# A change to a kernel

A Trainium2 kernel in raw Bass. Each change is traced through the code before it is run; then its result is given, and at the end why.

## The inputs

From the reference program:

~~~python
D_MODEL = 1024
BATCH = 1
SEQ = 512
DEPTH = 1
CHUNK = 64
Q_BLOCK = 128
HEAD_DIM = 64
N_HEADS_SPARSE = 8
N_HEADS_SB = 8
W_SPARSE = N_HEADS_SPARSE * HEAD_DIM
W_SB = N_HEADS_SB * HEAD_DIM
N_IDX_HEADS = 8
IDX_DIM = 64
INDEX_TOPK = 256
N_BUCKETS = 32
MAX_DISTANCE = 128
D_FF = -(-8 * D_MODEL // (3 * 256)) * 256
RMS_EPS = 1e-6
IN_SIZES = (W_SPARSE, W_SPARSE, W_SPARSE,
            N_IDX_HEADS * IDX_DIM, IDX_DIM, N_IDX_HEADS,
            W_SB, W_SB, W_SB,
            D_MODEL, D_MODEL)
IN_WIDTH = sum(IN_SIZES)
kernel_name = 'hybrid_dsa_stickbreaking_block'
_drawn_inputs = setup_inputs
def setup_inputs(seed: int = 0) -> dict:
    key = jax.random.key(seed)
    ks = jax.random.split(key, 16)
    f32 = jnp.float32
    def w(k, shape, fan_in):
        return jax.random.normal(k, shape, f32) * fan_in ** -0.5
    def gain(k):
        return 1.0 + 0.05 * jax.random.normal(k, (DEPTH, D_MODEL), f32)
    return {
        'x': jax.random.normal(ks[0], (BATCH, SEQ, D_MODEL), f32),
        'w_in': w(ks[1], (DEPTH, D_MODEL, IN_WIDTH), D_MODEL),
        'w_branch_sparse': w(ks[2], (DEPTH, W_SPARSE, D_MODEL), W_SPARSE),
        'w_branch_sb': w(ks[3], (DEPTH, W_SB, D_MODEL), W_SB),
        'w_out': w(ks[4], (DEPTH, D_MODEL, D_MODEL), D_MODEL),
        'w_gate_up': w(ks[5], (DEPTH, D_MODEL, 2 * D_FF), D_MODEL),
        'w_down': w(ks[6], (DEPTH, D_FF, D_MODEL), D_FF),
        'g_pre_mix': gain(ks[7]),
        'g_post_mix': gain(ks[8]),
        'g_pre_ffn': gain(ks[9]),
        'g_post_ffn': gain(ks[10]),
        'rel_bias': 0.5 * jax.random.normal(ks[11], (N_BUCKETS, N_HEADS_SPARSE), f32),
    }
def setup_inputs(seed=0):
    import zlib
    import numpy as np
    out = dict(_drawn_inputs(seed))
    spreads = {}
    factors = {}
    for name, (base, spread) in spreads.items():
        noise = np.random.default_rng([zlib.crc32(name.encode()), seed]).standard_normal(out[name].shape)
        drawn = base * np.exp(spread * noise) if base else spread * noise
        out[name] = __import__('jax').numpy.asarray(drawn.astype(out[name].dtype))
    for name, factor in factors.items():
        out[name] = (out[name] * factor).astype(out[name].dtype)
    return out
~~~

## The kernel

This version passes the check below. Parts that the changes do not touch are left out, as marked.

~~~python
import math
from contextlib import ExitStack
import numpy as np
import concourse.bass as bass
from concourse import mybir
F32 = mybir.dt.float32
F32R = mybir.dt.float32r
ACT = mybir.ActivationFunctionType
ALU = mybir.AluOpType
P = 128
D, S = 1024, 512
KC = D // P
TB = S // P
HD = 64
HEADS = 8
PAIRS = HEADS // 2
CHUNK = 64
TOPK = min(256, S // 4)
FF = -(-8 * D // (3 * 256)) * 256
# ... lines 20 to 25 stand in the diff
COL_QB = COL_KI + HD + HEADS
COL_KB, COL_VB = COL_QB + W, COL_QB + 2 * W
COL_GA = COL_QB + 3 * W
COL_GB = COL_GA + D
KW = HD + HEADS
# ... lines 31 to 36 left out
T_GA = T_QKA + 2 * PAIRS
T_GB = T_GA + KC
# ... lines 39 to 45 stand in the diff
ALL = 2 * HEADS
FILL = T_BR - T_FILL
GATES = T_GA - T_FILL
READ = PAIRS + 2
LAST = 4
# ... lines 51 to 57 left out
SHARE = 256
def fill_range(i, part):
    first = FIRST_FILL + i * sum(STEPS) + sum(STEPS[:part])
# ... lines 61 to 63 left out
def t5_bucket(rel):
    half = BUCKETS // 2
# ... lines 66 to 81 left out
def build(nc, first, gain_cols, first_kw, x, w_in, w_branch_sparse, w_branch_sb, w_out, w_gate_up, w_down,
          g_pre_mix, g_post_mix, g_pre_ffn, g_post_ffn, rel_bias, out):
    ctx = ExitStack()
    def sem(name):
        return ctx.enter_context(nc.semaphore(name))
    top = [0]
    def sb(name, cols, dt=F32, rows=P):
        shape = [rows] + (list(cols) if isinstance(cols, (list, tuple)) else [cols])
        t = nc.alloc_sbuf_tensor_at(name, shape, dt, offset=base + top[0])
        top[0] += -(-int(np.prod(shape[1:])) * 4 // 32) * 32
        return t
    base = -(-nc.sbuf_base // 512) * 512
    h_hi, h_lo = sb("h_hi", [KC, S], F32R), sb("h_lo", [KC, S], F32R)
    raw = sb("raw", [4, 1024])
    w_hi_at = top[0]
    w_hi, w_lo = sb("w_hi", [2, 1024], F32R), sb("w_lo", [2, 1024], F32R)
    ident = sb("ident", P)
    rel_in_rows = sb("rel_in_rows", HEADS, rows=BUCKETS)
    sumsq, var, std, rstd = (sb(n, 4 * TB + 1) for n in ("sumsq", "var", "std", "rstd"))
# ... lines 101 to 104 left out
    rel_far = sb("rel_far", 1, rows=HEADS)
    g_cols = sb("g_cols", KC)
    eps = sb("eps", 1)
    top[0] = zone1 = -(-top[0] // 512) * 512
# ... lines 109 to 113 left out
    zone2 = top[0]
# ... lines 115 to 123 left out
    end = top[0]
    top[0] = zone2
# ... lines 126 to 131 left out
    top[0] = zone2
    wi_t = sb("wi_t", S)
    r_row = sb("r_row", S)
    top[0] = ki_at
    x_square = sb("x_square", D)
    top[0] = w_hi_at
    warm, ones = sb("warm", P), sb("ones", P, F32R)
    r_hi, r_lo = sb("r_hi", TB, F32R), sb("r_lo", TB)
    top[0] = w_hi_at + 4 * D
    kw_raw = sb("kw_raw", [KC, KW])
    top[0] = w_hi_at + 4 * 2 * D
    wq_raw = sb("wq_raw", [RING, S])
    assert top[0] <= w_hi_at + 4 * 4 * D
    top[0] = zone2 - 4 * TRI
    kw_hi, kw_lo = sb("kw_hi", [KC, KW], F32R), sb("kw_lo", [KC, KW], F32R)
    assert top[0] <= zone2
    top[0] = zone1
# ... lines 149 to 152 left out
    top[0] = after_xg
    wv_hi, wv_lo = sb("wv_hi", [LAST, 1024], F32R), sb("wv_lo", [LAST, 1024], F32R)
    top[0] = heads_out
    wq_hi, wq_lo = sb("wq_hi", [KC, S], F32R), sb("wq_lo", [KC, S], F32R)
    top[0] = heads_out
    relu_buf = sb("relu_buf", [2, TRI])
    top[0] = heads_out
    keep_buf = sb("keep_buf", TRI)
    top[0] = heads_out + 4 * KC * S
    ends = sb("ends", TRI)
    top[0] = zone1
    wo_hi, wo_lo = sb("wo_hi", [LAST, D], F32R), sb("wo_lo", [LAST, D], F32R)
    wu_hi, wu_lo = sb("wu_hi", [2, D], F32R), sb("wu_lo", [2, D], F32R)
    top[0] = zone1
# ... lines 167 to 181 stand in the diff
    def bank(b, cols=512):
        return ps[:, b, 0:cols]
# ... lines 184 to 190 left out
    f_dram = nc.dram_tensor("f_dram", (HEADS, 384), F32, kind="Internal").ap()
    f_copies = nc.dram_tensor("f_copies", (HEADS, P, 384), F32, kind="Internal").ap()
# ... lines 193 to 204 stand in the diff
        "xg_hi_done", "xg_lo_done", "wq_hi_early_done", "wq_hi_done", "wq_lo_done")
    chunk_done, qi_rest_done = sems("chunk_done", "qi_rest_done")
    g_mix_in, g_ffn_in, g_out_in, wsb_in = sems("g_mix_in", "g_ffn_in", "g_out_in", "wsb_in")
    f_out, stored, toep_in = sem("f_out"), sem("stored"), sems("toep_in0", "toep_in1")
    raw_in, w_hi_done, w_lo_done, tile_done = sems("raw_in", "w_hi_done", "w_lo_done", "tile_done")
# ... lines 210 to 222 stand in the diff
    round_max, round_replaced, mask_done, far_masked = sems("round_max", "round_replaced", "mask_done", "far_masked")
    v_done, va_kept, vb_kept = sems("v_done", "va_kept", "vb_kept")
    qk_hi_done, q_lo_done, k_lo_done = sems("qk_hi_done", "q_lo_done", "k_lo_done")
    v_hi_done, v_lo_done, scores_done = sems("v_hi_done", "v_lo_done", "scores_done")
    out_done, o_hi_done, o_lo_done = sems("out_done", "o_hi_done", "o_lo_done")
    att_rest_done, att_out_done = sems("att_rest_done", "att_out_done")
    ends_done, keep_done, beta_done, scan_done = sems("ends_done", "keep_done", "beta_done", "scan_done")
    a_hi_done, a_lo_done = sems("a_hi_done", "a_lo_done")
    bias_mask_done, logits_done, neg_max_done, exp_done = sems("bias_mask_done", "logits_done", "neg_max_done", "exp_done")
    p_inv_done, probs_done, probs_turned = sems("p_inv_done", "probs_done", "probs_turned")
# ... lines 233 to 238 stand in the diff
    wup = w_gate_up[0].rearrange("(c p) n -> p c n", p=P)
    wbr = [w_branch_sparse[0].rearrange("(c p) n -> p c n", p=P),
           w_branch_sb[0].rearrange("(c p) n -> p c n", p=P)]
    block = ctx.enter_context(nc.Block())
    def at(i, n=1):
        return bass.ds(i, n)
    @block.sync
    def _(sp):
# ... lines 247 to 265 left out
        def pair(d, j, src, first=None):
            if not isinstance(d, int) or d >= 2:
                sp.wait_ge(w_lo_done, (d - 1) * 2)
            if not isinstance(d, int) or d >= 1:
                sp.wait_ge(raw_in, d * 32)
            if first:
                first(d, j)
            for u in range(2):
                dst, s = src(raw[:, at((d % 2) * 2 + u), :], j, u)
                sp.dma_start(dst, s).then_inc(raw_in, 16)
        def cols(w, first, step_j, step_u):
            def src(dst, j, u):
                return dst.rearrange("p o (c n) -> p (o c) n", c=KC), w[:, :, at(first + j * step_j + u * step_u, P)]
            return src
        def loop(first_tile, n, src):
            with sp.Fori(0, n) as j:
                pair(j + first_tile // 2, j, src)
        heads_b = cols(win, COL_QB, P, W)
        pair(T_QKB // 2, 0, heads_b)
        def v_rows(dst, j, u):
            d2 = dst.rearrange("p o (s n) -> p (o s) n", s=2)
            rows = w_in[0][at((2 * j + u) * P, P), :]
# ... lines 288 to 334 left out
        def rows(w):
            def src(dst, j, u):
                return dst.rearrange("p o n -> p (o n)"), w[at((2 * j + u) * P, P), :]
            return src
        for j in range(KC // 2):
            pair(T_OUT // 2 + j, j, rows(w_out[0]))
            if j < 2:
                sp.wait_ge(m_lo_done, 1)
                for t in (2 * j, 2 * j + 1):
                    sp.dma_start(x1[:, t, :], x_rows[:, t, :]).then_inc(x1_in[t], 16)
            if j == 2:
# ... lines 346 to 357 stand in the diff
        for n in range(2):
            sp.wait_ge(y_done[1], 2 + n)
            if n:
                sp.wait_ge(y_done[0], 3)
            half = slice(n * 512, (n + 1) * 512)
# ... lines 363 to 365 left out
    def _(pe):
        mm = nc.tensor.matmul
# ... lines 368 to 370 left out
        def chunk_mms(acc, slot, c, first, last, a_hi_, a_lo_, hi=w_hi, lo=w_lo):
# ... lines 372 to 376 left out
        def proj_part(acc, slot, c0, c1, hi=w_hi, lo=w_lo):
# ... lines 378 to 380 left out
        def proj_blocks(i, t0, t1):
            hi, lo = (w_hi, w_lo) if i < 2 else (wu_hi, wu_lo)
# ... lines 383 to 386 left out
        def token_block(t, slot, act_hi_, act_lo_, first, last, hi=w_hi, lo=w_lo):
# ... lines 388 to 392 left out
        def token_tile(slot, act_hi_, act_lo_, first, last, order=range(TB), before=None, signal=None,
                       hi=w_hi, lo=w_lo):
            for i, t in enumerate(order):
                if before:
                    before(i)
                ins = token_block(t, slot, act_hi_, act_lo_, first, last, hi, lo)
                if signal is not None and i < TB - 1:
                    ins.then_inc(signal, 1)
            return ins
# ... lines 402 to 408 left out
        def block_by_block(end, hi, lo, acts, ready, before=None, lead=LAST, blocks=TB):
# ... lines 410 to 427 left out
        def first_part(tile, u, t0, t1):
            if t0 == 0:
                weights(tile + u)
            pe.wait_ge(h_lo_done, t1)
# ... lines 432 to 438 stand in the diff
            for j in range(PAIRS):
                if first and j == PAIRS // 2:
                    pe.wait_ge(wq_hi_early_done, 1)
                ins = mm(bank(j), w[:, c, j * P:(j + 1) * P], act[:, c, :], start=first, stop=last)
# ... lines 443 to 449 stand in the diff
                mm(bank(7), ones[:, :], diag_lo, start=False, stop=True).then_inc(r_spread, 1)
# ... lines 451 to 468 left out
        for c in range(KC):
            acc = ps[0:KW, 6, :]
# ... lines 471 to 474 left out
        def indexer_scores(h):
# ... lines 476 to 487 left out
            for b in (3, 2, 1):
                n, rows = (b + 1) * P, slice(b * P, (b + 1) * P)
# ... lines 490 to 617 left out
        for c in range(KC // 2):
            pe.wait_ge(m_lo_done, c + 1)
            weights(T_OUT + c)
            token_tile(c % 2, m_hi[:, c, :], m_lo[:, c, :], c == 0, False,
                       order=(0, 2, 1, 3) if c == 0 else range(TB),
                       before=out_banks if c == 0 else None).then_inc(tile_done, 1)
# ... lines 624 to 634 left out
        def up(j):
            for u in range(2):
                for g in range(2):
                    weights(T_UP + 4 * j + 2 * u + g)
# ... lines 639 to 659 stand in the diff
                down(j * 2 + u, u, False)
        block_by_block(T_END, wd_hi, wd_lo, [(h_hi[:, i, :], h_lo[:, i, :]) for i in range(LAST)],
                       lambda i: activations(FC - LAST + i), lead=2, blocks=TB - 1)
        block_in_halves(TB - 1, wd_hi, wd_lo, [(h_hi[:, i, :], h_lo[:, i, :]) for i in range(LAST)])
# ... lines 664 to 674 stand in the diff
        def split_qk(i):
            g, h = i // 2, i % 2
            r = slice(HD * h, HD * h + HD)
# ... lines 678 to 692 left out
        def square(k, t, src, dst):
            run(dst, src, ACT.Square, accum_out=sumsq[:, k * TB + t:k * TB + t + 1]).then_inc(squared[k], 1)
# ... lines 695 to 723 left out
        sc.sem_inc(acc_free, PAIRS)
        sc.wait_ge(g_cols_in, 16)
        round_x(0)
# ... lines 727 to 733 stand in the diff
        for c in range(TB + 1, KC):
            round_x(c)
# ... lines 736 to 756 left out
        def split_value(c):
            hi, _, slot = value_slot(c)
# ... lines 759 to 842 left out
        def gate(slot):
# ... lines 844 to 881 left out
        split(T_OUT // 2 + 1, 1)
        for c in range(KC // 2, KC):
            sc.wait_ge(raw_in, (T_OUT + c) // 2 * 32 + 32)
            sc.wait_ge(m_lo_done, KC)
# ... lines 886 to 897 stand in the diff
        nc.scalar.preload_act_table(ACT.Sqrt)
        def square_out(t):
            square_sum(1, t, T_OUT + KC, 0)
# ... lines 901 to 921 left out
        second_norm(2)
        second_norm(3)
# ... lines 924 to 938 stand in the diff
            run(w_hi[:, u, :], raw[:, (T_UP + u) % 4, :], ACT.Copy).then_inc(w_hi_done, 1)
            if u == 0:
# ... lines 941 to 954 stand in the diff
            c = FC - LAST + i
            sc.wait_ge(raw_in, (T_DOWN + c) // 2 * 32 + 32)
            run(wd_hi[:, i, :], raw[:, (T_DOWN + c) % 4, :], ACT.Copy).then_inc(w_hi_done, 1)
# ... lines 958 to 964 stand in the diff
                sc.wait_ge(block_done, 2 * (TB - 1) + 1)
            else:
                sc.wait_ge(tile_done, T_END - LAST + 1)
            k = 4 * TB - 1 + n
            run(silu[:, n, :], bank(2 * TB - 2 + n), ACT.Square, accum_out=sumsq[:, k:k + 1]).then_inc(squared[3], 1)
        k = 4 * TB - 1
        sc.wait_ge(half_var, 1)
        sc.wait_ge(squared[3], TB + 1)
# ... lines 973 to 979 stand in the diff
        sub = ALU.subtract
        nc.gpsimd.memset(ones[:, :].bitcast(F32), 1.0).then_inc(const, 1)
        nc.gpsimd.memset(ident[:, :], 0.0).then_inc(const_gp, 1)
# ... lines 983 to 991 stand in the diff
            gp.wait_ge(w_lo_done, tiles)
            gp.wait_ge(q_lo_done, i + 2)
            gp.wait_ge(qk_hi_done, 3 * i + 1)
            nc.gpsimd.tensor_tensor(q_lo[r, h, :], proj[r, 2 * g, :], q_twice[r, h, :], sub).then_inc(q_lo_done, 1)
# ... lines 996 to 1031 left out
        def bias_part(first_run, end_run):
            for b, first, last in runs[first_run:end_run]:
                ins = nc.gpsimd.tensor_scalar(f_bias[:, first:last], rel_t[:, b:b + 1].to_broadcast([HEADS, last - first]),
                                              1.0, None, ALU.mult)
            return ins
# ... lines 1037 to 1043 stand in the diff
        gp.wait_ge(wq_lo_done, KC)
        nc.gpsimd.tensor_tensor(kw_lo[:, :, :], kw_raw[:, :, :], kw_hi[:, :, :], sub).then_inc(kw_lo_done, 1)
# ... lines 1046 to 1054 left out
        def split_value(c):
            hi, lo, slot = value_slot(c)
# ... lines 1057 to 1085 left out
        def split_fill(k):
            hi, lo, slot = fill_slot(k)
# ... lines 1088 to 1098 left out
        for i in range(ALL):
            first, end = fill_range(i, 0)
# ... lines 1101 to 1125 left out
        split(T_UP // 2, 0)
        split(T_UP // 2, 1)
        for u in range(2):
            gp.wait_ge(w_hi_done, T_UP + u + 3)
# ... lines 1130 to 1138 stand in the diff
            gp.wait_ge(w_hi_done, t + 1)
# ... lines 1140 to 1149 stand in the diff
        sub = ALU.subtract
        def inverse(k, t):
            i = slice(k * TB + t, k * TB + t + 1)
# ... lines 1153 to 1155 left out
        def scale_rows(k, t, dst, src, gain):
            inverse(k, t)
            stt(dst, src, rstd[:, k * TB + t:k * TB + t + 1], gain, ALU.mult, ALU.mult).then_inc(x_normed, 1)
        def rest_turned(t):
            ve.wait_ge(h_hi_done, t + 1)
# ... lines 1161 to 1168 stand in the diff
            stt(xg_lo[:, c, :], x_t[:, c, :], g_cols[:, c:c + 1], xg_hi[:, c, :], ALU.mult, sub).then_inc(xg_lo_done, 1)
        def make_h(c):
            if c >= 2:
                ve.wait_ge(xh_lo_done, c - 1)
            stt(bank(4 + c % 2), x_t[:, c, :], g_cols[:, c:c + 1], bank(7), ALU.mult, ALU.mult).then_inc(xh_made, 1)
        def rest_h(c):
            ve.wait_ge(xh_hi_done, c + 1)
            tt(h_lo[:, c, :], bank(4 + c % 2), h_hi[:, c, :], sub).then_inc(xh_lo_done, 1)
# ... lines 1177 to 1184 stand in the diff
            tt(qi_lo[:, t, :], bank(t), qi_hi[:, t, :], sub).then_inc(qi_rest_done, 1)
        def round_wq(c):
            ve.wait_ge(wq_in[c], 16)
            half = 0 if c else W // 2
# ... lines 1189 to 1198 left out
        rest_x(TB)
        ve.wait_ge(ident_turned, 1)
# ... lines 1201 to 1213 stand in the diff
        ve.wait_ge(r_spread, 1)
# ... lines 1215 to 1383 left out
        def two_banks(t):
            return ps[:, 2 * t:2 * t + 2, :].rearrange("p b n -> p (b n)")
        def scale_sum(dst, norm, t, gain):
            inverse(norm, t)
            stt(dst, two_banks(t), rstd[:, norm * TB + t:norm * TB + t + 1], gain[:, :],
                ALU.mult, ALU.mult).then_inc(y_normed, 1)
# ... lines 1390 to 1417 left out
        def up(j):
            for u in range(2):
                ve.wait_ge(silu_done, j * 2 + (u + 1))
                ve.wait_ge(tile_done, j * 4 + (T_UP + 2 * u + 2))
                tt(act[:, at(j * 2 + u), :], silu[:, at(u), :], ps[:, 2 * u + 1:2 * u + 2, :], ALU.mult).then_inc(act_done, 1)
        def rest_act(j):
# ... lines 1424 to 1433 stand in the diff
            c = FC - LAST + i
            ve.wait_ge(d_hi_done, c + 1)
# ... lines 1436 to 1445 stand in the diff
        tt(bank(2 * t), bank(2 * t), g_out_row[:, halves[0]], ALU.mult).then_inc(y_normed, 1)
        ts(var[:, i:i + 1], sumsq[:, i:i + 1], 1.0 / D, EPS, ALU.mult, ALU.add).then_inc(half_var, 1)
        ve.wait_ge(squared[3], TB + 1)
        tt(bank(2 * t + 1), bank(2 * t + 1), g_out_row[:, halves[1]], ALU.mult).then_inc(y_normed, 1)
        inverse(3, t)
        ve.wait_ge(y_normed, 2 * TB + 1)
        for n, cols in enumerate((512, 512 - SHARE)):
            if n:
                ve.wait_ge(share_scaled, 1)
            part = slice(n * 512, n * 512 + cols)
# ... lines 1456 to 1459 left out
def kernel(**inputs):
# ... lines 1461 to 1468 left out
    for name, a in laid.items():
        arrays[f"in_{name}"] = np.ascontiguousarray(a)
        args.append(nc.dram_tensor(f"in_{name}", a.shape, F32, kind="ExternalInput").ap())
    for name in _INS:
        a = np.ascontiguousarray(inputs[name])
        arrays[f"in_{name}"] = a
        args.append(nc.dram_tensor(f"in_{name}", a.shape, mybir.dt.from_np(a.dtype), kind="ExternalInput").ap())
    args.append(nc.dram_tensor("out", (1, S, D), F32, kind="ExternalOutput").ap())
    build(nc, *args)
    return run_bass_kernel_spmd(nc, [arrays], core_ids=[0]).results[0]["out"]
~~~

## The check

Each version is built for the chip and then run in the instruction-level simulator with its race detector on. The run must end, and the outputs must be finite and agree with the reference within bounds. A version can fail by a data race, a semaphore race, a deadlock, NaN or inf, wrong values, a read of memory that it has not written, or a refusal by the build. The simulator fills memory that was never written with NaN and refuses most reads of bytes that still belong to an earlier tile.

## Change 1, to the kernel above

~~~diff
--- before.py
+++ after.py
@@ -20,6 +20,9 @@
 FC = FF // P
 EPS = 1e-6
 BUCKETS, MAX_DISTANCE = 32, 128
+HALF = S // 2
+Q = KC // 2 * P
+SEVENS = FC - 4
 W = HEADS * HD
 COL_QA, COL_KA, COL_VA, COL_QI = 0, W, 2 * W, 3 * W
 COL_KI = 4 * W
@@ -39,7 +42,8 @@
 T_BR = T_GB + KC
 T_OUT = T_BR + KC
 T_UP = T_OUT + KC
-T_DOWN = T_UP + 2 * FC
+PLAIN = 4
+T_DOWN = T_UP + 2 * PLAIN
 T_END = T_DOWN + FC
 PACK = {4: 0, 3: 512, 1: 896, 2: 1024}
 TRI = 1280
@@ -167,15 +171,49 @@
     wd_hi, wd_lo = sb("wd_hi", [LAST, D], F32R), sb("wd_lo", [LAST, D], F32R)
     top[0] = zone1
     act = sb("act", [FC, S])
-    d_hi, d_lo = sb("d_hi", [2, S], F32R), sb("d_lo", [2, S], F32R)
-    silu = sb("silu", [2, S])
+    sets_at = top[0]
+    top[0] = sets_at + 4 * 3 * D
     y_buf = sb("y_buf", [TB, D])
-    g_mix_row, g_out_row, g_ffn_row = sb("g_mix_row", D), sb("g_out_row", D), sb("g_ffn_row", D)
+    rows_at = top[0]
+    g_mix_row = sb("g_mix_row", D)
+    top[0] += 4 * D
+    g_ffn_row = sb("g_ffn_row", D)
+    gate_2 = sb("gate_2", HALF)
     assert top[0] <= zone2
     top[0] = zone2
     m_hi, m_lo = sb("m_hi", [KC, S], F32R), sb("m_lo", [KC, S], F32R)
     x1 = sb("x1", [TB, D])
-    top[0] = end = max(end, top[0])
+    silu = sb("silu", [2, S])
+    p1_kept, p5_kept, u2, u3 = (sb(n, HALF) for n in ("p1_kept", "p5_kept", "u2", "u3"))
+    top[0] = sets_at
+    quart_hi, quart_lo = [sb("quart_hi0", 3 * Q, F32R)], [sb("quart_lo0", 3 * Q, F32R)]
+    sum_hi, sum_lo = [sb("sum_hi0", 4 * Q, F32R)], [sb("sum_lo0", 4 * Q, F32R)]
+    assert top[0] <= rows_at
+    top[0] = rows_at
+    quart_hi.append(sb("quart_hi1", 3 * Q, F32R))
+    quart_lo.append(sb("quart_lo1", 3 * Q, F32R))
+    assert top[0] <= zone2 - 4 * HALF
+    top[0] = w_hi_at
+    sum_hi.append(sb("sum_hi1", 4 * Q, F32R))
+    sum_lo.append(sb("sum_lo1", 4 * Q, F32R))
+    sums = []
+    for n in range(2):
+        top[0] = w_hi_at + 4 * 4 * Q if n else rows_at - 4 * 4 * Q
+        sums.append(sb(f"sums{n}", 4 * Q))
+    top[0] = sets_at
+    wn_hi, wn_lo = sb("wn_hi", [2, D], F32R), sb("wn_lo", [2, D], F32R)
+    d_hi, d_lo = sb("d_hi", [2, S], F32R), sb("d_lo", [2, S], F32R)
+    g_out_row = sb("g_out_row", D)
+    assert top[0] <= rows_at
+    top[0] = zone2
+    t_hi, t_lo = sb("t_hi", [4, KC // 2, HALF], F32R), sb("t_lo", [4, KC // 2, HALF], F32R)
+    top[0] = zone2 + 4 * KC * S
+    t_sums = sb("t_sums", [4, KC // 2, HALF])
+    top[0] = zone2
+    y_end = sb("y_end", [TB, D])
+    top[0] = zone1 + 4 * 8 * S
+    early, late = sb("early", [KC, HALF]), sb("late", [KC // 2, HALF])
+    top[0] = end
     f_bias = sb("f_bias", 384, rows=HEADS)
     ps = ctx.enter_context(nc.psum_tensor("ps", [P, 8, 512], F32))
     flat = ps[:, :, :].rearrange("p b n -> p (b n)")
@@ -193,12 +231,12 @@
     def sems(*names):
         return [sem(n) for n in names]
     diag_hi, diag_lo = h_lo[:, KC - 2, :], h_lo[:, KC - 1, :]
-    r_hi_done, r_lo_done = sem("r_hi_done"), sem("r_lo_done")
+    r_done = sem("r_done")
     x_in_got, x1_in = sems(*(f"x_in_got{t}" for t in range(TB))), sems(*(f"x1_in{t}" for t in range(TB)))
     small_in, kw_in, g_cols_in = sems("small_in", "kw_in", "g_cols_in")
     x_t_in, wq_in = sems(*(f"x_t_in{c}" for c in range(KC))), sems(*(f"wq_in{c}" for c in range(KC)))
     qi_twice_in = sems(*(f"qi_twice_in{t}" for t in range(PAIRS)))
-    warm_done, ident_turned, diag_done, r_spread, r_kept = sems("warm_done", "ident_turned", "diag_done", "r_spread", "r_kept")
+    ident_turned, diag_done, r_spread, r_kept = sems("ident_turned", "diag_done", "r_spread", "r_kept")
     wq_part_done = sem("wq_part_done")
     xh_made, xh_hi_done, xh_lo_done, ki_scaled = sems("xh_made", "xh_hi_done", "xh_lo_done", "ki_scaled")
     xg_hi_done, xg_lo_done, wq_hi_early_done, wq_hi_done, wq_lo_done = sems(
@@ -210,13 +248,13 @@
     acc_free = sem("acc_free")
     squared, root_done, inverse_done = (
         sems(*(f"{n}{k}" for k in range(4))) for n in ("squared", "root_done", "inverse_done"))
-    eps_set = sem("eps_set")
+    warm_eps_set = sem("warm_eps_set")
     x_normed, block_turned, h_hi_done, h_lo_done = sems("x_normed", "block_turned", "h_hi_done", "h_lo_done")
     block_done, y_normed, x1_done = sems("block_done", "y_normed", "x1_done")
     share_scaled = sem("share_scaled")
     y_done, half_var = sems("y_done0", "y_done1"), sem("half_var")
     const, const_gp, edges_done = sems("const", "const_gp", "edges_done")
-    small_turned, far_kept, small_kept = sems("small_turned", "far_kept", "small_kept")
+    small_turned, small_kept = sems("small_turned", "small_kept")
     kw_hi_done, kw_lo_done, kw_done, wi_done, w_tok_done = sems("kw_hi_done", "kw_lo_done", "kw_done", "wi_done", "w_tok_done")
     wi_t_done, ki_hi_done, ki_halves_done, qi_hi_done, ki_zeroed = sems("wi_t_done", "ki_hi_done", "ki_halves_done", "qi_hi_done", "ki_zeroed")
     idx_scores, idx_relu, idx_summed = sems("idx_scores", "idx_relu", "idx_summed")
@@ -233,6 +271,10 @@
     sigmoid_done, gated, mixed, summed = sems("sigmoid_done", "gated", "mixed", "summed")
     m_hi_done, m_lo_done = sems("m_hi_done", "m_lo_done")
     silu_done, act_done, d_hi_done, d_lo_done = sems("silu_done", "act_done", "d_hi_done", "d_lo_done")
+    early_made, t_hi_done, t_done = sems("early_made", "t_hi_done", "t_done")
+    up_in, sum_made, parts_hi_done, parts_lo_done, last_lo_done = sems(
+        "up_in", "sum_made", "parts_hi_done", "parts_lo_done", "last_lo_done")
+    product_done, product_kept, summed_up = sems("product_done", "product_kept", "summed_up")
     out_rows = out[0].rearrange("(t p) d -> p t d", p=P)
     x_rows = x[0].rearrange("(t p) d -> p t d", p=P)
     win = w_in[0].rearrange("(c p) n -> p c n", p=P)
@@ -346,12 +388,38 @@
                 sp.wait_ge(m_lo_done, KC)
                 sp.dma_start(g_mix_row[:, :], g_post_mix[0:1, :].partition_broadcast(P)).then_inc(g_mix_in, 16)
                 sp.dma_start(g_ffn_row[:, :], g_pre_ffn[0:1, :].partition_broadcast(P)).then_inc(g_ffn_in, 16)
-        for j in range(2):
+        for j in range(PLAIN):
             pair(T_UP // 2 + j, j, cols(wup, 0, P, FF))
-        sp.dma_start(g_out_row[:, :], g_post_ffn[0:1, :].partition_broadcast(P)).then_inc(g_out_in, 16)
-        with sp.Fori(2, FC) as j:
-            pair(j + T_UP // 2, j, cols(wup, 0, P, FF))
-        loop(T_DOWN, FC // 2, rows(w_down[0]))
+        def quarters(p, v):
+            gate, up_ = (raw[:, 2 * v + u, :].rearrange("p (c n) -> p c n", c=KC) for u in range(2))
+            sp.dma_start(gate, wup[:, :, at(p * P + PLAIN * P, P)]).then_inc(up_in, 16)
+            for k in range(2):
+                half = slice(KC // 2 * (1 - k), KC // 2 * (2 - k))
+                sp.dma_start(up_[:, KC // 2 * k:KC // 2 * k + KC // 2, :],
+                             wup[:, half, at(p * P + (PLAIN * P + FF), P)]).then_inc(up_in, 16)
+        def raw_free(n):
+            sp.wait_ge(sum_made, n * 4)
+            sp.wait_ge(parts_lo_done, n * 3)
+            sp.wait_ge(last_lo_done, n)
+        sp.wait_ge(raw_in, T_DOWN * 16)
+        for p in range(2):
+            sp.wait_ge(w_lo_done, T_DOWN - 2 + 2 * p)
+            if p:
+                sp.wait_ge(up_in, 48)
+            quarters(p, p)
+        for p in range(2, SEVENS):
+            sp.wait_ge(up_in, p * 48)
+            raw_free(p - 1)
+            quarters(p, p % 2)
+        sp.wait_ge(up_in, 48 * SEVENS)
+        for k in range(2):
+            raw_free(SEVENS - 1 + k)
+            pair(T_DOWN // 2 + k, k, rows(w_down[0]))
+            if k == 0:
+                sp.wait_ge(product_done, 7 * (SEVENS - 1))
+                sp.dma_start(g_out_row[:, :], g_post_ffn[0:1, :].partition_broadcast(P)).then_inc(g_out_in, 16)
+        with sp.Fori(2, FC // 2) as j:
+            pair(j + T_DOWN // 2, j, rows(w_down[0]))
         for t in range(TB - 1):
             sp.wait_ge(y_done[t // 2], t % 2 + 1)
             sp.dma_start(out_rows[:, t, :], x1[:, t, :]).then_inc(stored, 16)
@@ -432,7 +500,7 @@
             ins = proj_blocks(u, t0, t1)
             if t1 == TB:
                 ins.then_inc(tile_done, 1)
-        pe.wait_ge(warm_done, 1)
+        pe.wait_ge(warm_eps_set, 1)
         for _ in range(WARM):
             mm(bank(4)[:, 0:P], warm[:, :], warm[:, :], start=True, stop=True)
         def first_pass(w, act, c, first, last):
@@ -443,7 +511,7 @@
             return ins
         for c in range(KC):
             if c == TB + 1:
-                pe.wait_ge(small_kept, 1)
+                pe.wait_ge(small_kept, 2)
                 pe.wait_ge(diag_done, 1)
                 mm(bank(7), ones[:, :], diag_hi, start=True, stop=False)
                 pe.wait_ge(diag_done, 2)
@@ -639,21 +707,66 @@
                     if g == 0:
                         pe.wait_ge(act_done, 2 * j + u + 1)
                     proj_part(bank(2 * u + g), g, 0, KC).then_inc(tile_done, 1)
-        with pe.Fori(1, FC // 2) as j:
-            up(j)
+        up(1)
+        def product(acc, hi, lo, first_col, b_hi, b_lo, first):
+            for c in range(KC // 2):
+                col = slice(first_col + c * P, first_col + (c + 1) * P)
+                mm(acc, hi[:, col], b_hi[:, c, :], start=first and c == 0, stop=False, skip_group_check=True)
+                mm(acc, hi[:, col], b_lo[:, c, :], start=False, stop=False, skip_group_check=True)
+                ins = mm(acc, lo[:, col], b_hi[:, c, :], start=False, stop=c == KC // 2 - 1, skip_group_check=True)
+            return ins
+        def h_quarter(k, t):
+            part = slice(KC // 2 * k, KC // 2 * (k + 1)), slice(HALF * t, HALF * (t + 1))
+            return h_hi[:, part[0], part[1]], h_lo[:, part[0], part[1]]
+        def t_sum(i):
+            return t_hi[:, i, :, :], t_lo[:, i, :, :]
+        def seven(p, v):
+            first_bank = 4 - 4 * v
+            a, b1, c, b2 = (bank(first_bank + n, HALF) for n in range(4))
+            q_hi_, q_lo_, s_hi_, s_lo_ = quart_hi[v], quart_lo[v], sum_hi[v], sum_lo[v]
+            pe.wait_ge(parts_hi_done, p * 3 + 1)
+            pe.wait_ge(parts_lo_done, p * 3 + 1)
+            pe.wait_ge(silu_done, p * 2 + 1)
+            product(a, q_hi_, q_lo_, 0, *h_quarter(0, 0), True).then_inc(product_done, 1)
+            pe.wait_ge(parts_hi_done, p * 3 + 2)
+            pe.wait_ge(parts_lo_done, p * 3 + 2)
+            pe.wait_ge(summed_up, p * 5 + 1)
+            product(b1, s_hi_, s_lo_, Q, *t_sum(2), True).then_inc(product_done, 1)
+            pe.wait_ge(summed_up, p * 5 + 4)
+            product(c, s_hi_, s_lo_, 0, *t_sum(0), True).then_inc(product_done, 1)
+            pe.wait_ge(parts_hi_done, p * 3 + 3)
+            pe.wait_ge(parts_lo_done, p * 3 + 3)
+            pe.wait_ge(summed_up, p * 5 + 5)
+            product(b2, s_hi_, s_lo_, 2 * Q, *t_sum(1), True).then_inc(product_done, 1)
+            pe.wait_ge(product_kept, p * 2 + 1)
+            product(a, q_hi_, q_lo_, Q, *h_quarter(1, 0), False).then_inc(product_done, 1)
+            pe.wait_ge(product_kept, p * 2 + 2)
+            product(c, s_hi_, s_lo_, 3 * Q, *h_quarter(1, 1), False).then_inc(product_done, 1)
+            pe.wait_ge(last_lo_done, p + 1)
+            pe.wait_ge(summed_up, p * 5 + 12)
+            product(b2, q_hi_, q_lo_, 2 * Q, *t_sum(3), False).then_inc(product_done, 1)
+        pe.wait_ge(t_hi_done, 5)
+        pe.wait_ge(t_done, 8)
+        seven(0, 0)
+        pe.wait_ge(act_done, 2 + PLAIN)
+        with pe.Fori(0, SEVENS // 2 - 1) as j:
+            for v in (1, 0):
+                seven(j * 2 + (2 - v), v)
+        seven(SEVENS - 1, 1)
         def activations(c):
             pe.wait_ge(d_hi_done, c + 1)
             pe.wait_ge(d_lo_done, c + 1)
         def down(c, u, first, order=range(TB), before=None):
             weights(c + T_DOWN)
             activations(c)
-            token_tile(u, d_hi[:, u, :], d_lo[:, u, :], first, False, order=order, before=before).then_inc(tile_done, 1)
+            token_tile(u, d_hi[:, u, :], d_lo[:, u, :], first, False, order=order, before=before,
+                       hi=wn_hi, lo=wn_lo).then_inc(tile_done, 1)
         def down_banks(i):
             if i == 0:
                 pe.wait_ge(act_done, 1 + FC)
-            if i == TB - 1:
+            if i == TB // 2:
                 pe.wait_ge(act_done, 2 + FC)
-        down(0, 0, True, order=(0, 2, 3, 1), before=down_banks)
+        down(0, 0, True, order=(2, 3, 0, 1), before=down_banks)
         down(1, 1, False)
         with pe.Fori(1, (FC - LAST) // 2) as j:
             for u in range(2):
@@ -664,11 +777,11 @@
     @block.scalar
     def _(sc):
         run = nc.scalar.activation
-        def split(d, u):
+        def split(d, u, hi=w_hi):
             sc.wait_ge(raw_in, d * 32 + 32)
             if not isinstance(d, int) or d >= 1:
                 sc.wait_ge(tile_done, d * 2 + (u - 1))
-            run(w_hi[:, at(u), :], raw[:, at((d % 2) * 2 + u), :], ACT.Copy).then_inc(w_hi_done, 1)
+            run(hi[:, at(u), :], raw[:, at((d % 2) * 2 + u), :], ACT.Copy).then_inc(w_hi_done, 1)
         def read_out(t, u, slot, scale):
             sc.wait_ge(tile_done, t + 1)
             run(proj[:, at(slot), :], ps[:, at(u), :], ACT.Copy, scale=scale).then_inc(acc_free, 1)
@@ -727,7 +840,7 @@
         for c in range(1, TB + 1):
             round_x(c)
             square_x(c - 1)
-        sc.wait_ge(eps_set, 1)
+        sc.wait_ge(warm_eps_set, 2)
         sc.wait_ge(ident_turned, 1)
         sc.wait_ge(squared[0], TB)
         run(bank(5)[:, P:P + TB], sumsq[:, 0:TB], ACT.Sqrt, scale=1.0 / D, bias=eps[:, 0:1]).then_inc(root_done[0], 1)
@@ -886,12 +999,12 @@
             run(wo_hi[:, c - KC // 2, :], raw[:, (T_OUT + c) % 4, :], ACT.Copy).then_inc(w_hi_done, 1)
         def two_banks(t):
             return ps[:, 2 * t:2 * t + 2, :].rearrange("p b n -> p (b n)")
-        def square_sum(k, t, end_tile, blocks):
+        def square_sum(k, t, end_tile, blocks, left=y_buf):
             if t < TB - 1:
                 sc.wait_ge(block_done, blocks + t + 1)
             else:
                 sc.wait_ge(tile_done, end_tile)
-            square(k, t, two_banks(t), y_buf[:, t, :])
+            square(k, t, two_banks(t), left[:, t, :])
         def square_x1(t):
             sc.wait_ge(x1_done, t + 1)
             square(2, t, x1[:, t, :], y_buf[:, t, :])
@@ -924,15 +1037,10 @@
         round_turned(2)
         nc.scalar.preload_act_table(ACT.Silu)
         round_turned(3)
-        def round_act(c, u):
-            sc.wait_ge(act_done, c + 3)
-            run(d_hi[:, at(u), :], act[:, at(c), :], ACT.Copy).then_inc(d_hi_done, 1)
-        def up(j):
-            for u in range(2):
-                split(j * 2 + (T_UP // 2 + u + 1), 0)
-                sc.wait_ge(act_done, j * 2 + (u + 1))
-                run(silu[:, u, :], bank(2 * u), ACT.Silu).then_inc(silu_done, 1)
-                split(j * 2 + (T_UP // 2 + u + 1), 1)
+        def halves_of(k):
+            return ps[:, 4 + k:7 + k:2, :].rearrange("p t (c n) -> p c t n", n=P)
+        sc.wait_ge(h_lo_done, TB)
+        run(late[:, :, :].rearrange("p c (t n) -> p c t n", n=P), halves_of(0), ACT.Copy).then_inc(t_hi_done, 1)
         sc.wait_ge(raw_in, T_UP // 2 * 32 + 96)
         for u in range(2):
             sc.wait_ge(tile_done, T_UP + u + 1)
@@ -941,14 +1049,68 @@
                 run(silu[:, 0, :], bank(0), ACT.Silu).then_inc(silu_done, 1)
         sc.wait_ge(tile_done, T_UP + 3)
         run(silu[:, 1, :], bank(2), ACT.Silu).then_inc(silu_done, 1)
-        with sc.Fori(1, FC // 2 - 1) as j:
-            up(j)
+        for n in range(2):
+            sc.wait_ge(t_done, 2 * n + 2)
+            for i in (2 * n, 2 * n + 1):
+                run(t_hi[:, i, :, :], t_sums[:, i, :, :], ACT.Copy).then_inc(t_hi_done, 1)
+        def quarters_hi(p, v):
+            sc.wait_ge(up_in, p * 48 + 48)
+            run(quart_hi[v][:, 0:2 * Q], raw[:, 2 * v, :], ACT.Copy)
+            run(quart_hi[v][:, 2 * Q:3 * Q], raw[:, 2 * v + 1, 0:Q], ACT.Copy).then_inc(parts_hi_done, 1)
+        def sums_hi(p, v, n):
+            sc.wait_ge(sum_made, p * 4 + (n + 3))
+            part = slice(2 * Q * n, 2 * Q * (n + 1))
+            run(sum_hi[v][:, part], sums[v][:, part], ACT.Copy).then_inc(parts_hi_done, 1)
+        split(T_UP // 2 + 3, 0)
+        sc.wait_ge(act_done, 3)
+        run(silu[:, 0, :], bank(0), ACT.Silu).then_inc(silu_done, 1)
+        split(T_UP // 2 + 3, 1)
+        quarters_hi(0, 0)
+        sums_hi(0, 0, 0)
+        sums_hi(0, 0, 1)
+        sc.wait_ge(tile_done, T_DOWN - 1)
+        sc.wait_ge(act_done, 4)
+        run(silu[:, 1, :], bank(2), ACT.Silu).then_inc(silu_done, 1)
+        def first_kept(p, v):
+            sc.wait_ge(product_done, p * 7 + 1)
+            run(p1_kept[:, :], bank(4 - 4 * v, HALF), ACT.Copy).then_inc(product_kept, 1)
+        def fifth_kept(p, v):
+            sc.wait_ge(product_done, p * 7 + 3)
+            run(p5_kept[:, :], bank(4 - 4 * v + 2, HALF), ACT.Copy).then_inc(product_kept, 1)
+        def silu_gates(p, v):
+            sc.wait_ge(product_done, p * 7 + 5)
+            sc.wait_ge(act_done, p + (2 + PLAIN))
+            run(silu[:, 0, 0:HALF], bank(4 - 4 * v, HALF), ACT.Silu).then_inc(silu_done, 1)
+            sc.wait_ge(summed_up, p * 5 + 14)
+            run(silu[:, 0, HALF:S], gate_2[:, :], ACT.Silu).then_inc(silu_done, 1)
+        def window(p, v):
+            quarters_hi(p + 1, 1 - v)
+            first_kept(p, v)
+            fifth_kept(p, v)
+            sums_hi(p + 1, 1 - v, 0)
+            sums_hi(p + 1, 1 - v, 1)
+            silu_gates(p, v)
+        sc.wait_ge(tile_done, T_DOWN)
+        window(0, 0)
+        with sc.Fori(0, SEVENS // 2 - 1) as j:
+            for v in (1, 0):
+                sc.wait_ge(product_done, j * 14 + 7 * (2 - v))
+                window(j * 2 + (2 - v), v)
+        def round_act(c, u):
+            sc.wait_ge(act_done, c + 3)
+            run(d_hi[:, at(u), :], act[:, at(c), :], ACT.Copy).then_inc(d_hi_done, 1)
+        p = SEVENS - 1
+        sc.wait_ge(product_done, 7 * p)
+        split(T_DOWN // 2, 0, wn_hi)
+        first_kept(p, 1)
+        split(T_DOWN // 2, 1, wn_hi)
+        fifth_kept(p, 1)
         round_act(0, 0)
         round_act(1, 1)
-        up(FC // 2 - 1)
+        silu_gates(p, 1)
         with sc.Fori(0, (FC - LAST) // 2 - 1) as j:
             for u in range(2):
-                split(j + (T_DOWN // 2 + 1), u)
+                split(j + (T_DOWN // 2 + 1), u, wn_hi)
                 round_act(j * 2 + (u + 2), u)
         sc.wait_ge(d_lo_done, 2 * LAST)
         for i in range(LAST):
@@ -958,7 +1120,7 @@
             run(h_hi[:, i, :], act[:, c, :], ACT.Copy).then_inc(d_hi_done, 1)
         nc.scalar.preload_act_table(ACT.Sqrt)
         for t in range(TB - 1):
-            square_sum(3, t, T_END, TB - 1)
+            square_sum(3, t, T_END, TB - 1, y_end)
             root(3, t)
         for n in range(2):
             if n == 0:
@@ -973,7 +1135,7 @@
         run(std[:, k:k + 1], sumsq[:, k + 1:k + 2], ACT.Sqrt, scale=1.0 / D, bias=var[:, k:k + 1]).then_inc(root_done[3], 1)
         sc.wait_ge(inverse_done[3], TB)
         sc.wait_ge(y_normed, 2 * TB + 1)
-        run(y_buf[:, TB - 1, D - SHARE:D], bank(2 * TB - 1)[:, 512 - SHARE:512], ACT.Copy,
+        run(y_end[:, TB - 1, D - SHARE:D], bank(2 * TB - 1)[:, 512 - SHARE:512], ACT.Copy,
             scale=rstd[:, k:k + 1]).then_inc(share_scaled, 1)
     @block.gpsimd
     def _(gp):
@@ -983,9 +1145,9 @@
         gp.wait_ge(const_gp, 1)
         nc.gpsimd.affine_select(ident[:, :], ident[:, :], pattern=[[-1, P]], base=0, channel_multiplier=1,
                                 compare_op=ALU.not_equal, fill=1.0).then_inc(const, 1)
-        def split(d, u):
+        def split(d, u, hi=w_hi, lo=w_lo):
             gp.wait_ge(w_hi_done, d * 2 + (u + 1))
-            nc.gpsimd.tensor_tensor(w_lo[:, at(u), :], raw[:, at((d % 2) * 2 + u), :], w_hi[:, at(u), :], sub).then_inc(w_lo_done, 1)
+            nc.gpsimd.tensor_tensor(lo[:, at(u), :], raw[:, at((d % 2) * 2 + u), :], hi[:, at(u), :], sub).then_inc(w_lo_done, 1)
         def split_qk(i, tiles):
             g, h = i // 2, i % 2
             r = slice(HD * h, HD * h + HD)
@@ -1037,7 +1199,7 @@
         for c in range(KC):
             rest_wq(c)
             if c == 2:
-                gp.wait_ge(small_kept, 1)
+                gp.wait_ge(small_kept, 2)
             if 2 <= c < KC - 1:
                 bias_part(4 * (c - 2), 4 * (c - 1))
         gp.wait_ge(kw_hi_done, 1)
@@ -1130,9 +1292,25 @@
             if u == 0:
                 gp.wait_ge(x_normed, 2)
             nc.gpsimd.tensor_tensor(wu_lo[:, u, :], raw[:, (T_UP + 2 + u) % 4, :], wu_hi[:, u, :], sub).then_inc(w_lo_done, 1)
-        with gp.Fori(T_UP // 2 + 2, (T_END - LAST) // 2) as d:
+        gp.wait_ge(x_normed, TB)
+        for k in range(2):
+            part = slice(KC // 2 * k, KC // 2 * (k + 1))
+            nc.gpsimd.tensor_tensor(early[:, part, :], h_hi[:, part, 0:HALF], h_lo[:, part, 0:HALF],
+                                    ALU.add).then_inc(early_made, 1)
+        for d in range(T_UP // 2 + 2, T_DOWN // 2):
             for u in range(2):
                 split(d, u)
+        def last_quarter(p, v):
+            gp.wait_ge(parts_hi_done, p * 3 + 1)
+            part = slice(2 * Q, 3 * Q)
+            nc.gpsimd.tensor_tensor(quart_lo[v][:, part], raw[:, 2 * v + 1, 0:Q], quart_hi[v][:, part],
+                                    sub).then_inc(last_lo_done, 1)
+        with gp.Fori(0, SEVENS // 2) as j:
+            for v in range(2):
+                last_quarter(j * 2 + v, v)
+        with gp.Fori(T_DOWN // 2, (T_END - LAST) // 2) as d:
+            for u in range(2):
+                split(d, u, wn_hi, wn_lo)
         gp.wait_ge(d_lo_done, 4 * LAST)
         for i in range(LAST):
             t = T_END - LAST + i
@@ -1140,10 +1318,10 @@
             nc.gpsimd.tensor_tensor(wd_lo[:, i, :], raw[:, t % 4, :], wd_hi[:, i, :], sub).then_inc(w_lo_done, 1)
         for t in range(2):
             gp.wait_ge(y_normed, TB + t + 1)
-            nc.gpsimd.tensor_tensor(x1[:, t, :], x1[:, t, :], y_buf[:, t, :], ALU.add).then_inc(y_done[0], 1)
+            nc.gpsimd.tensor_tensor(x1[:, t, :], x1[:, t, :], y_end[:, t, :], ALU.add).then_inc(y_done[0], 1)
         gp.wait_ge(share_scaled, 1)
         t, share = TB - 1, slice(D - SHARE, D)
-        nc.gpsimd.tensor_tensor(x1[:, t, share], x1[:, t, share], y_buf[:, t, share], ALU.add).then_inc(y_done[0], 1)
+        nc.gpsimd.tensor_tensor(x1[:, t, share], x1[:, t, share], y_end[:, t, share], ALU.add).then_inc(y_done[0], 1)
     @block.vector
     def _(ve):
         stt, tt, ts = nc.vector.scalar_tensor_tensor, nc.vector.tensor_tensor, nc.vector.tensor_scalar
@@ -1161,8 +1339,8 @@
             b = 2 * t
             tt(h_lo[:, :, t * P:(t + 1) * P], flat[:, b * 512:(b + 2) * 512].rearrange("p (c n) -> p c n", n=P),
                h_hi[:, :, t * P:(t + 1) * P], sub).then_inc(h_lo_done, 1)
-        nc.vector.memset(warm[:, :], 0.0).then_inc(warm_done, 1)
-        nc.vector.memset(eps[:, :], EPS).then_inc(eps_set, 1)
+        nc.vector.memset(warm[:, :], 0.0).then_inc(warm_eps_set, 1)
+        nc.vector.memset(eps[:, :], EPS).then_inc(warm_eps_set, 1)
         ve.sem_inc(act_done, 2)
         def rest_x(c):
             ve.wait_ge(xg_hi_done, c + 1)
@@ -1177,8 +1355,8 @@
         def rel_kept():
             far = t5_bucket(-MAX_DISTANCE - 1)
             ve.wait_ge(small_turned, 1)
-            nc.vector.tensor_copy(rel_far[:, :], ps[0:HEADS, 7, far:far + 1]).then_inc(far_kept, 1)
-            ve.wait_ge(far_kept, 1)
+            nc.vector.tensor_copy(rel_far[:, :], ps[0:HEADS, 7, far:far + 1]).then_inc(small_kept, 1)
+            ve.wait_ge(small_kept, 1)
             ts(rel_t[:, :], ps[0:HEADS, 7, 0:BUCKETS], rel_far[:, 0:1], None, sub).then_inc(small_kept, 1)
         def rest_qi(t):
             ve.wait_ge(qi_hi_done, t + 1)
@@ -1201,13 +1379,13 @@
         ve.wait_ge(root_done[0], 1)
         nc.vector.reciprocal(rstd[:, 0:TB], bank(5)[:, P:P + TB]).then_inc(inverse_done[0], 1)
         ve.wait_ge(inverse_done[0], 1)
-        nc.vector.tensor_copy(r_hi[:, :], rstd[:, 0:TB]).then_inc(r_hi_done, 1)
-        ve.wait_ge(r_hi_done, 1)
+        nc.vector.tensor_copy(r_hi[:, :], rstd[:, 0:TB]).then_inc(r_done, 1)
+        ve.wait_ge(r_done, 1)
         turned = bank(5, P).unsqueeze(1).to_broadcast([P, TB, P])
         tt(diag_hi.rearrange("p (t n) -> p t n", n=P), turned,
            r_hi[:, :].unsqueeze(2).to_broadcast([P, TB, P]), ALU.mult).then_inc(diag_done, 1)
-        tt(r_lo[:, :], rstd[:, 0:TB], r_hi[:, :], sub).then_inc(r_lo_done, 1)
-        ve.wait_ge(r_lo_done, 1)
+        tt(r_lo[:, :], rstd[:, 0:TB], r_hi[:, :], sub).then_inc(r_done, 1)
+        ve.wait_ge(r_done, 2)
         tt(diag_lo.rearrange("p (t n) -> p t n", n=P), turned,
            r_lo[:, :].unsqueeze(2).to_broadcast([P, TB, P]), ALU.mult).then_inc(diag_done, 1)
         rest_x(TB + 1)
@@ -1424,10 +1602,113 @@
             for u in range(2):
                 ve.wait_ge(d_hi_done, j * 2 + (u + 1))
                 tt(d_lo[:, at(u), :], act[:, at(j * 2 + u), :], d_hi[:, at(u), :], sub).then_inc(d_lo_done, 1)
-        with ve.Fori(0, FC // 2 - 1) as j:
-            up(j)
+        ve.wait_ge(early_made, 2)
+        ve.wait_ge(t_hi_done, 1)
+        def t_plain(i):
+            return t_sums[:, i, :, :]
+        def in_blocks(part):
+            return part.rearrange("p c (t n) -> p c t n", n=P)
+        late_down = ps[:, 5:8:2, :].rearrange("p t (c n) -> p c t n", n=P)
+        tt(t_plain(0), early[:, 0:KC // 2, :], late[:, :, :], sub).then_inc(t_done, 1)
+        tt(in_blocks(t_plain(1)), late_down, in_blocks(late[:, :, :]), sub).then_inc(t_done, 1)
+        ve.wait_ge(t_done, 1)
+        for t in range(2):
+            col = slice(t * P, (t + 1) * P)
+            ins = stt(t_plain(2)[:, :, col], t_plain(0)[:, :, col], -1.0, late_down[:, :, t, :], ALU.mult, sub)
+        ins.then_inc(t_done, 1)
+        ve.wait_ge(t_done, 3)
+        stt(t_plain(3), t_plain(2), -1.0, early[:, KC // 2:KC, :], ALU.mult, sub).then_inc(t_done, 1)
+        up(0)
+        def t_rest(i):
+            ve.wait_ge(t_hi_done, i + 2)
+            ve.wait_ge(t_done, 4)
+            tt(t_lo[:, i, :, :], t_plain(i), t_hi[:, i, :, :], sub).then_inc(t_done, 1)
+        for i in range(4):
+            t_rest(i)
+        def quarter(v, n):
+            return raw[:, 2 * v + n // 2, n % 2 * Q:(n % 2 + 1) * Q]
+        def sum_of(p, v, i, x_, y_, made=None):
+            if made:
+                ve.wait_ge(sum_made, p * 4 + made)
+            tt(sums[v][:, i * Q:(i + 1) * Q], x_, y_, ALU.add).then_inc(sum_made, 1)
+        def sum_part(v, i):
+            return sums[v][:, i * Q:(i + 1) * Q]
+        def first_sums(p, v):
+            ve.wait_ge(up_in, p * 48 + 48)
+            sum_of(p, v, 0, quarter(v, 3), quarter(v, 2))
+            sum_of(p, v, 2, quarter(v, 0), quarter(v, 3))
+        def second_sum(p, v):
+            sum_of(p, v, 1, sum_part(v, 0), quarter(v, 0), 1)
+        def third_sum(p, v):
+            sum_of(p, v, 3, sum_part(v, 1), quarter(v, 1), 3)
+        def quarters_rest(p, v):
+            ve.wait_ge(parts_hi_done, p * 3 + 1)
+            tt(quart_lo[v][:, 0:2 * Q], raw[:, 2 * v, :], quart_hi[v][:, 0:2 * Q], sub).then_inc(parts_lo_done, 1)
+        def sums_rest(p, v, n):
+            ve.wait_ge(sum_made, p * 4 + 4)
+            ve.wait_ge(parts_hi_done, p * 3 + (n + 2))
+            part = slice(2 * Q * n, 2 * Q * (n + 1))
+            tt(sum_lo[v][:, part], sums[v][:, part], sum_hi[v][:, part], sub).then_inc(parts_lo_done, 1)
+        def products(v):
+            return (bank(4 - 4 * v + n, HALF) for n in range(4))
+        def sum_u2(p, v):
+            ve.wait_ge(product_kept, p * 2 + 1)
+            ve.wait_ge(product_done, p * 7 + 2)
+            ve.wait_ge(summed_up, p * 5 + 10)
+            tt(u2[:, :], bank(4 - 4 * v + 1, HALF), p1_kept[:, :], ALU.add).then_inc(summed_up, 1)
+        def sum_u3(p, v):
+            ve.wait_ge(product_done, p * 7 + 4)
+            ve.wait_ge(summed_up, p * 5 + 11)
+            tt(u3[:, :], bank(4 - 4 * v + 3, HALF), u2[:, :], ALU.add).then_inc(summed_up, 1)
+        def up_2(p):
+            ve.wait_ge(product_kept, p * 2 + 2)
+            ve.wait_ge(summed_up, p * 5 + 12)
+            ve.wait_ge(act_done, p + (2 + PLAIN))
+            tt(silu[:, 1, HALF:S], u3[:, :], p5_kept[:, :], ALU.add).then_inc(summed_up, 1)
+        def gate_two(p, v):
+            ve.wait_ge(product_done, p * 7 + 6)
+            ve.wait_ge(silu_done, p * 2 + PLAIN)
+            tt(gate_2[:, :], bank(4 - 4 * v + 2, HALF), u2[:, :], ALU.add).then_inc(summed_up, 1)
+        def finish_pair(p, v):
+            ve.wait_ge(product_done, p * 7 + 7)
+            tt(silu[:, 1, 0:HALF], bank(4 - 4 * v + 3, HALF), u2[:, :], ALU.add).then_inc(summed_up, 1)
+            ve.wait_ge(silu_done, p * 2 + (PLAIN + 2))
+            ve.wait_ge(summed_up, p * 5 + 15)
+            stt(act[:, at(p + PLAIN), :], silu[:, 1, :], -1.0, silu[:, 0, :], ALU.mult, ALU.mult).then_inc(act_done, 1)
+        first_sums(0, 0)
+        second_sum(0, 0)
+        third_sum(0, 0)
+        quarters_rest(0, 0)
+        sums_rest(0, 0, 0)
+        sums_rest(0, 0, 1)
+        up(1)
+        ve.sem_inc(summed_up, 10)
+        def window(p, v):
+            n, w = p + 1, 1 - v
+            first_sums(n, w)
+            sum_u2(p, v)
+            second_sum(n, w)
+            quarters_rest(n, w)
+            sum_u3(p, v)
+            up_2(p)
+            third_sum(n, w)
+            sums_rest(n, w, 0)
+            gate_two(p, v)
+            sums_rest(n, w, 1)
+        ve.wait_ge(tile_done, T_DOWN)
+        window(0, 0)
+        with ve.Fori(0, SEVENS // 2 - 1) as j:
+            for v in (1, 0):
+                finish_pair(j * 2 + (1 - v), 1 - v)
+                window(j * 2 + (2 - v), v)
+        p = SEVENS - 1
+        finish_pair(p - 1, 0)
+        sum_u2(p, 1)
+        sum_u3(p, 1)
+        up_2(p)
         rest_act(0)
-        up(FC // 2 - 1)
+        gate_two(p, 1)
+        finish_pair(p, 1)
         with ve.Fori(1, (FC - LAST) // 2) as j:
             rest_act(j)
         for i in range(LAST):
@@ -1436,10 +1717,10 @@
             tt(h_lo[:, i, :], act[:, c, :], h_hi[:, i, :], sub).then_inc(d_lo_done, 1)
         ve.wait_ge(g_out_in, 16)
         for t in range(TB - 1):
-            scale_sum(y_buf[:, t, :], 3, t, g_out_row)
+            scale_sum(y_end[:, t, :], 3, t, g_out_row)
         ve.wait_ge(x1_done, TB)
         ve.wait_ge(y_normed, TB + TB - 1)
-        tt(x1[:, TB - 2, :], x1[:, TB - 2, :], y_buf[:, TB - 2, :], ALU.add).then_inc(y_done[1], 1)
+        tt(x1[:, TB - 2, :], x1[:, TB - 2, :], y_end[:, TB - 2, :], ALU.add).then_inc(y_done[1], 1)
         t, i = TB - 1, 4 * TB - 1
         halves = [slice(n * 512, (n + 1) * 512) for n in range(2)]
         ve.wait_ge(squared[3], TB)
~~~

### Trace

1. Hunks in order.
- Constants: HALF=256, Q=512, FC=22, SEVENS=18, PLAIN=4, T_DOWN=T_UP+8.
- Memory map: quart, sum and sums sets, wn, t_hi/t_lo/t_sums, y_end, early and late. silu moves to the zone2 area.
- Semaphores: r_done, warm_eps_set and small_kept absorb others, and eleven are new.
- SP: `quarters`, `raw_free`, later g_out_row.
- PE: small_kept 2, `product`, `seven`, down order (2,3,0,1).
- ACT: late, t_hi, quarters_hi, sums_hi, kept copies, gates, wn_hi.
- GpSimd: early, last_quarter, wn split.
- DVE: merged semaphores, T sums, sums, u2/u3, finish_pair.

2. Algebra. `up_` holds chunks 4-7 first, so q0=A11, q1=A12 (gate), q2=up chunks 4-7, q3=up chunks 0-3. Treat up as negated: A21=-q3, A22=-q2. Then sum0=q3+q2=-S1, sum1=sum0+q0=-S2, sum2=q0+q3=S3, sum3=sum1+q1=S4. On the h side, t0=B11-B12=-T1, t1=B22-B12=T3, t2=-t0-B22=-T2, t3=-t2-B21=T4. The seven products give P1, P6, P5, P7, then P2 added to a, P3 to c, and q2·t3=-P4 to b2. Results: a=C11, c+u2=C12, b2+u2=C21, u3+p5=C22. The up half is negated, and `-1.0, silu[:, 0, :], ALU.mult, ALU.mult` restores the sign. Values close.

3. Sources of the T sums. `ps[:, 4 + k:7 + k:2]` with k=0 takes banks 4 and 6, chunks 0-3 of token blocks 2 and 3. late_down takes 5 and 7. This matches `b = 2 * t` in rest_turned. ACT waits for h_lo_done 4; DVE waits for t_hi_done 1. PE overwrites banks 4-7 only after t_hi_done 5 and t_done 8. Closed.

4. Does `early` read h_lo before it is written? GpSimd waits only for `x_normed, TB`, while h_lo for t=0,1 comes from rest_turned on DVE. It is safe if DVE issues rest_turned(0) and (1) before the fourth scale_rows, since VectorE's queue is strict FIFO. That order is in left-out lines, so the printed code does not decide it.

5. Bank reuse by counts. summed_up starts at 10 by `sem_inc`; item p adds u2→5p+11, u3→12, up_2→13, gate_two→14, finish→15. PE waits 5p+1, 5p+4 and 5p+5 are u2, gate_two and finish of p-2, the last readers of b1, c and b2. `silu_done, p * 2 + 1` is the first silu of p-2 (4+2(p-2)+1), reader of a. For p=1, banks 0-3 last held the plain tiles, closed by `act_done, 2 + PLAIN`=6. For p=16 the waits are 33, 81, 84, 85: consistent. P2 waits for first_kept, P3 for fifth_kept, and -P4 for 5p+12, after u3 has read b2. PE and its readers are thus never on one bank together.

6. PSUM bits. The first product has start only at c=0; the later product uses start=False. Each accumulator owns a bank, so by the Trainium skill's PSUM page no other `first_mm` clears its bits, and the hardware allows a synchronised mid-group read.

7. Scratch reuse. p1_kept(p+1) follows product 7p+8, after PE's wait 5p+12, so u2(p) has read it. p5_kept(p+1): ACT itself waited for 5p+14 in silu_gates(p), past up_2. gate_2 is rewritten after silu_done 2p+4, the second silu of p-1. silu[1] upper half waits for act_done p+6, the product of p-1. u2 waits for 5p+10. All closed.

8. Overlaps. The v=0 set is 6+6+8+8=28 KiB, exactly rows_at. sums0 sits on sum_lo0; sums1 at w_hi_at+8 KiB sits on sum_lo1. Can the in-place subtraction hurt? sum_lo part n waits for parts_hi_done 3p+n+2, after ACT copied that part, and third_sum, which needs part 0, comes first on DVE. Rewriting for p+1 comes after finish_pair(p-1), with product_done 7p. ACT waits `j * 14 + 7 * (2 - v)`=7p. GpSimd's last_quarter follows parts_hi_done 3p+1 and inherits that. w_hi/w_lo are freed by `tile_done, T_DOWN` on both ACT and DVE.

9. Other aliases. wu_lo covers zone1+40..48 KiB and quart_hi0 starts at 44: split(T_UP//2+3, 0) waits for tile_done T_UP+5, past tiles T_UP+2 and +3. g_mix_row, g_ffn_row and y_buf come out at their old offsets 72, 80 and 56 KiB. early/late lie over act rows 8-13, written far later. t_lo over t_sums waits for t_done 4 and the matching t_hi. wn, d and g_out_row cover the v=0 set: ACT waits for 7·17=119, and the g_out_row DMA for the same 119.

10. raw slots. quarters(p) waits for raw_free(p-1): 4(p-1) sums, 3(p-1) rests, p-1 last quarters, exactly through p-2. up_in reaches 48p before the next three DMAs, so no wait is met by mixed partial increments; the Trainium skill's DMA page warns of that. Entry: w_lo_done T_DOWN-2 then T_DOWN frees raw 0-1 then 2-3 if T_DOWN is a multiple of 4. T_GA to T_UP adds 8 each; the base is left out. Return: raw_free(17), raw_free(18), raw_in 16·T_DOWN agrees.

11. Deadlock. Startup: DVE does up(0) before sums; ACT's third silu needs act_done 3, given. DVE up(1) needs silu 3, before which ACT needs nothing later from DVE. Window: second_sum → sums_hi 0; third_sum → sums_hi 1; gate_two needs product 6, which needs both kept copies; the second silu needs gate_two. No cycle. Trips: PE 0, 1..16, 17; ACT windows 0..16; DVE finishes 0..15, 16, 17; GpSimd 18.

12. Tail. rest_act(0) needs d_hi 1 and 2, which ACT issues before silu_gates(17). down starts on banks 4-7 after act_done 23 (p=16), and on banks 0-3 at i=2 after 24 (p=17). y_end over t_hi is written after down blocks, so after all `seven`.

13. Merged semaphores. warm is increment 1 and eps 2 on one engine; r_done 1 then 2; small_kept 2 replaces 1 in both printed waits. Semaphores grow by about eight. Operands: GpSimd touches only SBUF, and each DVE op has at most one PSUM input.

14. Forecast. Every printed dependency closes. The riskiest new access is `early` reading h_lo behind x_normed only, which rests on unseen DVE order; among the printed ones it is the in-place sum_lo write, closed by `ve.wait_ge(parts_hi_done, p * 3 + (n + 2))`. A pass is expected, with a data race as the main alternative.

Verdict before the run: it passes the check (chance of passing: 77 in 100).

### Result

The version passed the check. It also gave the right result on a Trainium2 chip.

## Why change 1 passed

A near version failed with a data race:

~~~text
RaceCondition: Single-core race (core 0)
READ(sums0_142) without proper synchronization with prior op WRITE(sums0_142) which is DVE instruction #445, but this READ is only synchronized with DVE instructions through #444.
Prior Instruction I-6303 : DVE TensorTensor wait:S[sum_made]>=1 out=[dt.float32@sums0_142_set+512:[[2048, 128], [1, 512]]] in=[dt.float32@sums0_142_set:[[2048, 128], [1, 512]], dt.float32@raw_51_set:[[4096, 128], [1, 512]]] op=AluOpType.add  update:S[sum_made]++1
[cut]
~~~

From that version to this one:

~~~diff
--- before.py
+++ after.py
@@ -408,9 +408,8 @@
                 sp.wait_ge(up_in, 48)
             quarters(p, p)
-        with sp.Fori(1, SEVENS // 2) as j:
-            for v in range(2):
-                sp.wait_ge(up_in, j * 96 + 48 * v)
-                raw_free(j * 2 + (v - 1))
-                quarters(j * 2 + v, v)
+        for p in range(2, SEVENS):
+            sp.wait_ge(up_in, p * 48)
+            raw_free(p - 1)
+            quarters(p, p % 2)
         sp.wait_ge(up_in, 48 * SEVENS)
         for k in range(2):
@@ -1060,5 +1059,5 @@
             run(quart_hi[v][:, 2 * Q:3 * Q], raw[:, 2 * v + 1, 0:Q], ACT.Copy).then_inc(parts_hi_done, 1)
         def sums_hi(p, v, n):
-            sc.wait_ge(sum_made, p * 4 + (2 * n + 2))
+            sc.wait_ge(sum_made, p * 4 + (n + 3))
             part = slice(2 * Q * n, 2 * Q * (n + 1))
             run(sum_hi[v][:, part], sums[v][:, part], ACT.Copy).then_inc(parts_hi_done, 1)
~~~

The easiest place to break is the count between DVE's sums and ACT's rounding. On one queue, `first_sums` writes quarters 0 and 2 (sum_made 4p+1, 4p+2), `second_sum` writes quarter 1 (4p+3), and `third_sum` writes quarter 3 (4p+4). `sums_hi(p, v, 0)` reads columns 0 to 1023, quarters 0 and 1, so it needs 4p+3. `sc.wait_ge(sum_made, p * 4 + (n + 3))` gives exactly that for n=0, and 4p+4 for n=1.

The near version waited `p * 4 + (2 * n + 2)`: 4p+2 for n=0, one short, and the same 4p+4 for n=1. The message names the unordered write: a DVE add to `sums0_142_set+512`, quarter 1, waiting for sum_made>=1, which is `second_sum(0, 0)`. Its reader is synchronized only through DVE #444, one instruction before #445. The reader is cut from the message; it is likely ACT's copy in `sums_hi(0, 0, 0)`.

The deciding rule is in the code: the wait must count increments in the order in which they are issued, 0, 2, 1, 3, not in the order of the columns. Nothing else made ACT wait for the third increment, the one of `second_sum`, before `sums_hi(p, v, 0)`. The in-place write of `sum_lo` is held by parts_hi_done 3p+n+2 and sum_made 4p+4.

The trace in hindsight. The forecast was right. Step 11 came closest to the deciding edge with "second_sum → sums_hi 0", but only as a deadlock order. No step set 4p+3 against the issue order 0, 2, 1, 3, and step 8 tested only the later overwrite, so this risk was passed over. The other counts recompute: p=16 gives 33, 81, 84, 85; the set is 28 KiB; semaphores grow by 11-3=8. Step 4 rested on left-out lines for `early` reading h_lo, and step 10 on an unprinted base for T_DOWN. In the simulator the pass settles both doubts; the separate chip run gave the right result.

To carry over. When one instruction reads several pieces that another engine writes out of column order under one counting semaphore, number the increments in issue order and check that the wait reaches the last piece in the read's own range.
